# Two-layer trunk: differential attention, gated short convolution, squared-ReLU MLPs, RMS norms

A Trainium2 kernel in Tile, and a series of changes to it. Each change is traced through the code, then its result is given.

Each weight and activation that `product` multiplies is split into a rounded float32r part and a remainder, and `product` adds three TensorE matmuls per K-tile into one PSUM bank. Attention runs head by head: `Attention.run` chooses the next PE step from a cost model, guarded by counters such as `scored`, `turned` and `weighed`, and `manual_schedule` fixes that order for the PE. ScalarE and VectorE evacuate the banks, apply exponentials and norms, and write the next operands, while DMAs on the sync queue move weights and residuals. After attention, `project_out`, `mlp` and `conv_in` work over column chunks, with `later` and `settle` placing each deferred `norm_step` before the code that reads its result. SBUF pools are entered and closed in turn on a left and a right side, and Tile orders engines by the tiles and slots that they share.

## The inputs

The reference program's inputs, by name, type and shape:

~~~text
x: float32 [1, 1024, 1024]
meta_tokens: float32 [16, 1024]
norm_g: float32 [2, 4, 1024]
w_in: float32 [2, 1024, 3072]
w_out: float32 [2, 1024, 1024]
lambda_params: float32 [1, 4, 64]
subln_g: float32 [1, 128]
conv_w: float32 [1, 3, 1024]
w_up: float32 [2, 1024, 4096]
w_down: float32 [2, 4096, 1024]
~~~

## The kernel

This version passes the check below.

~~~python
import math
from contextlib import ExitStack
import concourse.bass as bass
import concourse.tile as tile
from concourse import mybir
from concourse._compat import with_exitstack
from concourse.masks import make_identity
F32 = mybir.dt.float32
F32R = mybir.dt.float32r
AF = mybir.ActivationFunctionType
ALU = mybir.AluOpType
PSUM = bass.MemoryType.PSUM
DRAM = bass.MemoryType.DRAM
P = 128
D = 1024
KC = D // P
SEQ = 1024
META = 16
T0 = SEQ + META
LEAD = META - 2
T1 = T0 - LEAD
HEADS = 8
FF = 4 * D
FB = 4
NB = FF // (FB * P)
EPS = 1e-6
LAM_INIT = 0.8 - 0.6 * math.exp(-0.3 * 0)
MASKED = -3.0e38
CONV_ORDER = [0, 1, 3, 4, 2, 5] + list(range(6, 3 * KC))
REACH = T0 - P
BANKS = {"mm": 3, "s": 2, "t": 2, "o": 1}
E_BUFS = 3
MARGIN = 3.0
SUM_MARGIN = 0.2
S_AHEAD = 3.0
def spans(total, n):
    size = -(-total // n)
    size += size % 2
    return [(a, min(size, total - a)) for a in range(0, total, size)]
@with_exitstack
def trunk(ctx: ExitStack, tc: tile.TileContext, xt, wall, gains, lam_p, subln, convw, out):
    nc = tc.nc
    def pool(name, bufs=1, side="left"):
        return tc.tile_pool(name=name, bufs=bufs, side=side, reuse_waits="tile")
    cst = ctx.enter_context(pool("cst"))
    wp = ctx.enter_context(pool("wp", 2))
    psp = ctx.enter_context(tc.tile_pool(name="psp", bufs=2, space=PSUM))
    drp = ctx.enter_context(tc.tile_pool(name="drp", bufs=1, space=DRAM))
    tc.keep_in_program_order(nc.scalar.preload_act_table_set("natural_log_exp_and_others"))
    minus = cst.tile([P, P], F32, name="minus")
    nc.vector.memset(minus, -1.0)
    eps_t = cst.tile([P, 1], F32, name="eps_t")
    nc.vector.memset(eps_t, EPS)
    g = cst.tile([P, 64], F32, name="g")
    cw = cst.tile([P, 24], F32, name="cw")
    def gain(layer, which, c):
        i = (layer * 4 + which) * KC + c
        return g[:, i : i + 1]
    on_dram = drp.tile([HEADS, 2, P, T1], F32, name="on_dram")
    res_dram = [drp.tile([P, KC, T1], F32, name=f"res_dram{i}") for i in range(3)]
    taken = [0]
    wpools = [wp]
    def weights(eng=None, spare=None):
        i = taken[0]
        taken[0] += 1
        src = spare or wpools[i // 2 % len(wpools)]
        raw = (wp if spare else src).tile([P, 1024], F32, tag="w_raw", name=f"w_raw{i}", bufs=1)
        nc.sync.dma_start(raw, wall[i])
        hi = src.tile([P, 1024], F32R, tag="w_hi", name=f"w_hi{i}")
        nc.scalar.copy(hi, raw)
        lo = src.tile([P, 1024], F32R, tag="w_lo", name=f"w_lo{i}")
        (eng or nc.vector).tensor_sub(lo, raw, hi.bitcast(F32))
        return hi, lo
    count = [0]
    def bank(tag, name):
        count[0] += 1
        return psp.tile([P, 512], F32, tag=tag, name=f"{name}_{count[0]}", bufs=BANKS[tag])
    ROUND = ["mm", "s", "t", "mm", "s", "t", "mm"]
    turn = [0]
    def any_bank(name):
        turn[0] += 1
        return bank(ROUND[turn[0] % len(ROUND)], name)
    def product(ps, w, hi, lo, w0, ks, cols):
        wh, wl = w
        n, last = 0, 3 * len(ks) - 1
        for j, k in enumerate(ks):
            a, b = w0 + j * P, w0 + (j + 1) * P
            for lhs, rhs in ((wh, hi), (wh, lo), (wl, hi)):
                nc.tensor.matmul(ps, lhs[:, a:b], rhs(k, cols), start=n == 0, stop=n == last)
                n += 1
    def rsqrt_mean(tp, ps, dst, n, dim):
        q = tp.tile([P, n], F32, tag="q", name=f"q_{count[0]}")
        nc.scalar.activation(dst, ps, AF.Ln, scale=-1.0 / dim, bias=eps_t)
        nc.scalar.activation(dst, dst, AF.Exp, scale=-0.5)
        nc.scalar.activation(q, dst, AF.Square, scale=(0.5 / dim) ** 0.5)
        nc.vector.scalar_tensor_tensor(q, ps, -dim * EPS, q, ALU.add, ALU.mult)
        nc.vector.scalar_tensor_tensor(dst, q, 1.5, dst, ALU.add, ALU.mult)
    def total(sss, n):
        ps = bank("o", "sum")[:, :n]
        for i, ss in enumerate(sss):
            nc.tensor.matmul(ps, minus, ss, start=i == 0, stop=i == len(sss) - 1)
        return ps
    def add_square(tp, ss, src, first, n, eng=None, tag="sq"):
        if first:
            nc.scalar.activation(ss, src, AF.Square)
        else:
            sq = tp.tile([P, n], F32, tag=tag, name=f"sq_{count[0]}", bufs=2)
            nc.scalar.activation(sq, src, AF.Square)
            (eng or nc.gpsimd).tensor_add(ss, ss, sq)
    hp = ctx.enter_context(ExitStack())
    hpool = hp.enter_context(pool("hpool", side="right"))
    HH = hpool.tile([P, KC, T0], F32R, name="HH")
    HL = hpool.tile([P, KC, T0], F32R, name="HL")
    def hh(k, cols):
        return HH[:, k, cols[0] : cols[0] + cols[1]]
    def hl(k, cols):
        return HL[:, k, cols[0] : cols[0] + cols[1]]
    with pool("att") as att, tc.manual_schedule(engines={mybir.EngineType.PE}):
        with pool("xin", side="right") as xin:
            x = xin.tile([P, KC, T0], F32, name="x")
            cut = spans(T0, 3)
            def load(z, parts):
                c0, n = cut[z]
                step = KC // parts
                for c in range(0, KC, step):
                    nc.sync.dma_start(x[:, c : c + step, c0 : c0 + n], xt[:, c : c + step, c0 : c0 + n])
            load(0, 4)
            attention = Attention(tc, att, bank, weights, rsqrt_mean, total, HH, HL, on_dram)
            attention.first_weights(xin)
            nc.sync.dma_start(g, gains)
            load(1, 2)
            load(2, 2)
            nc.sync.dma_start(cw, convw)
            attention.constants(lam_p, subln)
            for z, (c0, n) in enumerate(cut):
                s = slice(c0, c0 + n)
                ss = xin.tile([P, n], F32, tag="xss", name=f"xss{z}", bufs=2)
                for c in range(KC):
                    add_square(xin, ss, x[:, c, s], c == 0, n, None if z == 1 else nc.vector, tag="sq1" if z == 1 else "sq")
                rs = xin.tile([P, n], F32, tag="xrs", name=f"xrs{c0}", bufs=2)
                rsqrt_mean(xin, total([ss], n), rs, n, D)
                for c in range(KC):
                    nc.vector.scalar_tensor_tensor(x[:, c, s], x[:, c, s], gain(0, 0, c), rs, ALU.mult, ALU.mult)
                    nc.scalar.copy(HH[:, c, s], x[:, c, s])
                    eng = nc.gpsimd if z and c % 2 else nc.vector
                    eng.tensor_sub(HL[:, c, s], x[:, c, s], HH[:, c, s].bitcast(F32))
                attention.project((1, 4, 9)[z])
        with pool("soft", side="right") as soft:
            attention.run(soft)
    for h in range(HEADS - 1):
        for t, H in ((0, HH), (1, HL)):
            nc.sync.dma_start(H[:, h, :T1].bitcast(F32), on_dram[h, t])
    sp = ctx.enter_context(pool("sp", 3))
    wpools.append(ctx.enter_context(pool("wx", 2)))
    def stat(name):
        return sp.tile([P, T1], F32, tag="stat", name=name)
    pending = []
    clock = [0.0]
    def later(us, cols, step, fn):
        pending.append((clock[0] + us, cols, step, fn))
    def run_due(due):
        while True:
            hit = [p for p in pending if due(p)]
            if not hit:
                return
            pending.remove(hit[0])
            hit[0][3]()
    def spent(matmuls, n):
        clock[0] += matmuls * (n + 7) / 2400
        run_due(lambda p: p[0] <= clock[0])
    def settle(step, cols):
        a, b = cols[0], cols[0] + cols[1]
        run_due(lambda p: p[2] <= step and p[1][0] < b and a < p[1][0] + p[1][1])
    def norm_step(tp, layer, which, m, mss, cols, res_in, res_out, nxt, H, L, ssn, wait):
        c0, n = cols
        s = slice(c0, c0 + n)
        def close():
            rsqrt_mean(tp, total([ssn[:, s]], n), ssn[:, s], n, D)
        def add():
            rs = mss[:, s]
            rsqrt_mean(tp, total([rs], n), rs, n, D)
            for c4 in range(0, KC, 4):
                cs = slice(c4, c4 + 4)
                st = tp.tile([P, 4, n], F32, tag="st", name=f"st_{count[0]}_{c4}", bufs=2)
                nc.sync.dma_start(st, res_in(cs, s))
                for c in range(c4, c4 + 4):
                    nc.vector.scalar_tensor_tensor(m[:, c, s], m[:, c, s], gain(layer, which, c), rs,
                                                   ALU.mult, ALU.mult)
                    eng = nc.gpsimd if nxt is None and c % 3 == 1 else nc.vector
                    eng.tensor_add(m[:, c, s], m[:, c, s], st[:, c - c4])
                    if nxt is None:
                        continue
                    gn = gain(nxt[0], nxt[1], c)
                    nc.scalar.activation(H[:, c, s], m[:, c, s], AF.Copy, scale=gn)
                    nc.vector.scalar_tensor_tensor(L[:, c, s], m[:, c, s], gn, H[:, c, s].bitcast(F32),
                                                   ALU.mult, ALU.subtract)
                    add_square(tp, ssn[:, s], m[:, c, s], c == 0, n, tag="sqn")
                nc.sync.dma_start(res_out(cs, s), m[:, cs, s])
            if nxt is not None:
                later(wait[1], cols, 1, close)
        later(wait[0], cols, 0, add)
    def project_out(tp, hi, lo, m, mss, chunks, after):
        for ms in [[0], [1], [2], [3], [4, 5, 6, 7]]:
            ws = [weights() for _ in ms]
            for cols in chunks:
                c0, n = cols
                s = slice(c0, c0 + n)
                for mi, w in zip(ms, ws):
                    ps = any_bank("mo")[:, :n]
                    product(ps, w, hi, lo, 0, range(KC), cols)
                    nc.scalar.copy(m[:, mi, s], ps)
                    add_square(tp, mss[:, s], m[:, mi, s], mi == 0, n)
                    if mi == KC - 1:
                        after(cols)
                    spent(3 * KC, n)
    def mlp(tp, fp, hi, lo, rs, target, head, chunks, tail, after):
        for b in range(NB):
            fh, fl = [], []
            for i in range(FB):
                fh.append(fp.tile([P, T1], F32R, tag="fh", name=f"fh_{b}_{i}", bufs=FB))
                fl.append(fp.tile([P, T1], F32R, tag="fl", name=f"fl_{b}_{i}", bufs=FB))
            for group in [list(range(FB))] if b == 0 else [[i] for i in range(FB)]:
                ws = [weights() for _ in group]
                for cols in head if b == 0 else chunks:
                    c0, n = cols
                    s = slice(c0, c0 + n)
                    for i, w in zip(group, ws):
                        ps = any_bank("up")[:, :n]
                        settle(0, cols)
                        product(ps, w, hi, lo, 0, range(KC), cols)
                        settle(1, cols)
                        r = fp.tile([P, n], F32, tag="r", name=f"r_{count[0]}", bufs=2)
                        nc.vector.scalar_tensor_tensor(r, ps, 0.0, rs[:, s], ALU.max, ALU.mult)
                        nc.scalar.activation(r, r, AF.Square)
                        nc.vector.tensor_copy(fh[i][:, s], r)
                        nc.vector.tensor_sub(fl[i][:, s], r, fh[i][:, s].bitcast(F32))
                        spent(3 * KC, n)
            last = b == NB - 1
            if b == 0:
                acc, ass = target()
            for group in [[0, 1, 2, 3]] if last else [[0], [1], [2], [3]]:
                ws = [weights() for _ in group]
                for cols in tail if last else chunks:
                    c0, n = cols
                    s = slice(c0, c0 + n)
                    for gi, w in zip(group, ws):
                        for half in range(2):
                            mi = 2 * gi + half
                            ps = any_bank("dn")[:, :n]
                            product(ps, w, lambda k, c: fh[k][:, c[0] : c[0] + c[1]],
                                    lambda k, c: fl[k][:, c[0] : c[0] + c[1]], half * FB * P, range(FB), cols)
                            if b == 0:
                                nc.scalar.copy(acc[:, mi, s], ps)
                            else:
                                nc.vector.tensor_add(acc[:, mi, s], acc[:, mi, s], ps)
                            if last:
                                add_square(tp, ass[:, s], acc[:, mi, s], mi == 0, n)
                                if mi == KC - 1:
                                    after(cols, acc, ass)
                            spent(3 * FB, n)
    cut0 = spans(T1, 3)
    conv_pool = ctx.enter_context(ExitStack())
    with pool("mlp0", 2) as mp:
        m = mp.tile([P, KC, T1], F32, tag="m", name="m0", bufs=1)
        mss, ssn = stat("mss0"), stat("ssn0")
        project_out(mp, hh, hl, m, mss, cut0, lambda cols: norm_step(
            mp, 0, 1, m, mss, cols, lambda c, s: xt[:, c, s.start + LEAD : s.stop + LEAD],
            lambda c, s: res_dram[0][:, c, s], (0, 2), HH, HL, ssn, (0, 15)))
        held = {}
        def target0():
            held["rs1"] = stat("rs1")
            return mp.tile([P, KC, T1], F32, tag="m", name="acc0", bufs=1), stat("ass0")
        with pool("ff0") as fp:
            mlp(mp, fp, hh, hl, ssn, target0, cut0, cut0, cut0, lambda cols, acc, ass: norm_step(
                mp, 0, 3, acc, ass, cols, lambda c, s: res_dram[0][:, c, s], lambda c, s: res_dram[1][:, c, s],
                (1, 0), HH, HL, held["rs1"], (0, 15)))
        rs1 = held["rs1"]
        cp = conv_pool.enter_context(pool("conv", 2, "right"))
        rsq = stat("rsq")
        cgs, ys = [], []
        def conv_in(group):
            ws = [weights() for _ in group]
            for cols in cut0:
                settle(0, cols)
                c0, n = cols
                s = slice(c0, c0 + n)
                y0, yn = (c0 - 2, n) if c0 else (0, n - 2)
                sy = slice(y0, y0 + yn)
                for (c, part), w in zip(group, ws):
                    ps = any_bank(part + "g")
                    if part == "c":
                        if c0 == 0:
                            cgs.append(cp.tile([P, T1], F32, tag="cg", name=f"cg{c}"))
                            ys.append(cp.tile([P, SEQ], F32, tag="y", name=f"y{c}"))
                        product(ps[:, :n], w, hh, hl, 0, range(KC), cols)
                        nc.scalar.copy(cgs[c][:, s], ps[:, :n])
                    elif part == "u":
                        cg, y = cgs[c], ys[c]
                        product(ps[:, :n], w, hh, hl, 0, range(KC), cols)
                        settle(1, cols)
                        if c == 0:
                            nc.vector.tensor_mul(rsq[:, s], rs1[:, s], rs1[:, s])
                        nc.vector.tensor_mul(cg[:, s], cg[:, s], ps[:, :n])
                        nc.vector.tensor_mul(cg[:, s], cg[:, s], rsq[:, s])
                        nc.scalar.activation(y[:, sy], cg[:, sy], AF.Copy, scale=cw[:, c : c + 1])
                        for j in (1, 2):
                            nc.vector.scalar_tensor_tensor(y[:, sy], cg[:, y0 + j : y0 + j + yn],
                                                           cw[:, j * KC + c : j * KC + c + 1], y[:, sy],
                                                           ALU.mult, ALU.add)
                        nc.vector.tensor_mul(y[:, sy], y[:, sy], rs1[:, y0 + 2 : y0 + 2 + yn])
                    else:
                        y = ys[c]
                        product(ps[:, :yn], w, hh, hl, 0, range(KC), (y0 + 2, yn))
                        nc.vector.tensor_mul(y[:, sy], y[:, sy], ps[:, :yn])
                        nc.scalar.copy(YH[:, c, sy], y[:, sy])
                        nc.vector.tensor_sub(YL[:, c, sy], y[:, sy], YH[:, c, sy].bitcast(F32))
                    spent(3 * KC, n)
        conv_in([(0, "c"), (0, "u"), (1, "c"), (1, "u")])
    yp = ctx.enter_context(pool("ypool"))
    YH = yp.tile([P, KC, SEQ], F32R, name="YH")
    YL = yp.tile([P, KC, SEQ], F32R, name="YL")
    def yh(k, cols):
        return YH[:, k, cols[0] : cols[0] + cols[1]]
    def yl(k, cols):
        return YL[:, k, cols[0] : cols[0] + cols[1]]
    for job in [(0, "b"), (1, "b")] + [(c, part) for c in range(2, KC) for part in "cub"]:
        conv_in([job])
    conv_pool.close()
    hp.close()
    cut1 = spans(SEQ, 2)
    with pool("mlp1", 2, "right") as mp:
        m = mp.tile([P, KC, SEQ], F32, tag="m", name="m1", bufs=1)
        mss, ssn = stat("mss1"), stat("ssn1")
        fine = spans(SEQ, 3)
        project_out(mp, yh, yl, m, mss, fine, lambda cols: norm_step(
            mp, 1, 1, m, mss, cols, lambda c, s: res_dram[1][:, c, s.start + 2 : s.stop + 2],
            lambda c, s: res_dram[2][:, c, s], (1, 2), YH, YL, ssn, (0, 15)))
        def target1():
            return mp.tile([P, KC, SEQ], F32, tag="m", name="acc1", bufs=1), stat("ass1")
        with pool("ff1", side="right") as fp:
            mlp(mp, fp, yh, yl, ssn, target1, fine, cut1, spans(SEQ, 4), lambda cols, acc, ass: norm_step(
                mp, 1, 3, acc, ass, cols, lambda c, s: res_dram[2][:, c, s], lambda c, s: out[:, c, s],
                None, None, None, None, (0, 0)))
        settle(1, (0, SEQ))
class Attention:
    def __init__(self, tc, att, bank, weights, rsqrt_mean, total, HH, HL, on_dram):
        nc = tc.nc
        self.nc, self.att, self.bank, self.weights = nc, att, bank, weights
        self.rsqrt_mean, self.total, self.HH, self.HL, self.on_dram = rsqrt_mean, total, HH, HL, on_dram
        self.ident = att.tile([P, P], F32, name="ident")
        make_identity(nc, self.ident)
        self.G = att.tile([P, T0], F32, name="G")
        nc.gpsimd.iota(self.G, [[1, T0]], base=-REACH, channel_multiplier=-1, allow_small_or_imprecise_dtypes=True)
        nc.gpsimd.affine_select(self.G, self.G, [[-1, T0]], ALU.is_ge, MASKED, base=REACH, channel_multiplier=1)
        self.first16 = att.tile([P, 1], F32, name="first16")
        nc.vector.memset(self.first16, 0.0)
        nc.vector.memset(self.first16[:META], 1.0)
        self.a_meta = att.tile([P, P], F32, name="a_meta")
        nc.vector.memset(self.a_meta, 0.0)
        self.heads = [{} for _ in range(HEADS)]
        self.pe = self.dve = self.act = 0.0
        self.products_done = 0
        self.mm_free = [0.0] * BANKS["mm"]
        self.fill = self.projections()
        self.more = True
    def first_weights(self, spare):
        self.ws = {}
        for part in "qkv":
            self.ws[part] = self.weights(self.nc.gpsimd, spare if part == "v" else None)
    def constants(self, lam_p, subln):
        nc, att = self.nc, self.att
        lv = att.tile([P, 4, 64], F32, name="lv")
        nc.sync.dma_start(lv, lam_p.to_broadcast((P, 256)).rearrange("p (a b) -> p a b", a=4))
        lj = att.tile([P, 64], F32, name="lj")
        ls = att.tile([P, 2], F32, name="ls")
        for i in range(2):
            nc.vector.tensor_mul(lj, lv[:, 2 * i], lv[:, 2 * i + 1])
            nc.vector.reduce_sum(ls[:, i : i + 1], lj, axis=mybir.AxisListType.X)
        nc.scalar.activation(ls, ls, AF.Exp)
        self.nlam = att.tile([P, 1], F32, name="nlam")
        nc.vector.tensor_sub(self.nlam, ls[:, 1:2], ls[:, 0:1])
        nc.vector.tensor_scalar_add(self.nlam, self.nlam, -LAM_INIT)
        self.gs = att.tile([P, 1], F32, name="gs")
        nc.sync.dma_start(self.gs, subln)
        nc.vector.tensor_scalar_mul(self.gs, self.gs, 1.0 - LAM_INIT)
    def on_act(self, cols, at, ops=1):
        cost = ops * 0.2 + cols * 0.00083
        self.act = max(self.act, self.pe) + cost
        return max(self.act, at + cost)
    def on_dve(self, cols, at, ops=1):
        cost = ops * 0.1 + cols * 0.00104
        self.dve = max(self.dve, self.pe) + cost
        return max(self.dve, at + cost)
    def projections(self):
        nc, cut = self.nc, spans(T0, 3)
        for h in range(HEADS):
            order = [(part, z) for part in "qkv" for z in range(3)]
            if h == 0:
                order.sort(key=lambda pz: pz[1])
            ws = {} if h else self.ws
            for part, z in order:
                yield h, part, z
                if z == 0:
                    if h:
                        ws[part] = self.weights(nc.gpsimd)
                    self.allocate(h, part)
                wh, wl = ws[part]
                c0, n = cut[z]
                s = slice(c0, c0 + n)
                ps = self.bank("mm", part)[:, :n]
                self.mm_free.sort()
                self.pe = max(self.pe, self.mm_free[0])
                for k in range(KC):
                    a = slice(k * P, (k + 1) * P)
                    nc.tensor.matmul(ps, wh[:, a], self.HH[:, k, s], start=k == 0, stop=False)
                    nc.tensor.matmul(ps, wh[:, a], self.HL[:, k, s], start=False, stop=False)
                    nc.tensor.matmul(ps, wl[:, a], self.HH[:, k, s], start=False, stop=k == KC - 1)
                    self.pe += 3 * (n + 7) / 2400
                    if k < KC - 1:
                        yield None
                self.mm_free[0] = self.settle(h, part, s, ps, n)
                self.products_done += 1
    def allocate(self, h, part):
        H, att = self.heads[h], self.att
        if part == "v":
            H["vt"] = att.tile([P, T0], F32, tag="vt", name=f"vt{h}")
        for t in {"q": ["Q"], "k": ["KH", "KL"], "v": []}[part]:
            H[t] = [att.tile([P, T0], F32R, tag=f"{t}{i}", name=f"{t}{i}_{h}", bufs=2) for i in range(2)]
    def settle(self, h, part, s, ps, n):
        nc, H = self.nc, self.heads[h]
        if part == "v":
            nc.scalar.copy(H["vt"][:, s], ps)
            done = self.on_act(n, self.pe)
            H["v"] = done
            return done
        qs = 64 ** -0.5 * 2.0 ** (h + 1)
        half = [slice(0, 64), slice(64, 128)]
        for i in range(2):
            own, other = half[i], half[1 - i]
            if part == "q":
                Q = H["Q"][i]
                nc.scalar.activation(Q[own, s], ps[own], AF.Copy, scale=qs)
                nc.vector.scalar_tensor_tensor(Q[other, s], ps[own], qs, Q[own, s].bitcast(F32),
                                               ALU.mult, ALU.subtract)
            else:
                KH, KL = H["KH"][i], H["KL"][i]
                nc.scalar.copy(KH[own, s], ps[own])
                nc.vector.tensor_sub(KL[own, s], ps[own], KH[own, s].bitcast(F32))
                for K in (KH, KL):
                    nc.sync.dma_start(K[other, s].bitcast(F32), K[own, s].bitcast(F32))
            done = self.on_dve(n, self.on_act(n, self.pe))
        H[part] = done + (3.0 if part == "k" else 0.3)
        return done
    def can_fill(self):
        if self.ahead is None:
            return self.more
        h, part, z = self.ahead
        if part in "qk":
            return self.scored >= (h - 1) * 9
        return self.turned_v >= h
    def step(self):
        try:
            self.ahead = next(self.fill)
        except StopIteration:
            self.more, self.ahead = False, None
    def project(self, products):
        self.ahead = None
        while self.products_done < products:
            self.step()
    def run(self, soft):
        nc = self.nc
        self.soft = soft
        self.scored = 0
        self.turned = 0
        self.turned_v = 0
        self.summed = 0
        self.weighed = 0
        blocks = [(h, i) for h in range(HEADS) for i in range(-1, 8)]
        ready = {}
        a_ready = 0.0
        s_free, t_free, o_free = [0.0] * BANKS["s"], [0.0] * BANKS["t"], 0.0
        steps = iter(())
        pieces, groups, vgroups = [], [], []
        pair_done = None
        A = {}
        while True:
            options = []
            if pair_done is not None:
                options.append((pair_done[0], 0, "sum"))
            if self.weighed < 4 * HEADS:
                h, pair = divmod(self.weighed, 4)
                if self.turned >= h * 9 + 2 * pair + 3 and self.turned_v > h and pair_done is None and not groups:
                    options.append((max(a_ready, o_free, self.heads[h]["v_ready"]), 1, "pv"))
            if not groups and self.turned < self.scored:
                h, i = blocks[self.turned]
                if self.weighed >= 4 * h + max(i, 0) // 2:
                    groups = self.groups(h, i)
            if groups:
                options.append((max(ready[self.turned], min(t_free)), 2, "turn"))
            h = self.turned_v
            if not vgroups and h < HEADS and self.weighed >= 4 * h and self.complete(h, "v"):
                self.heads[h]["V"] = [self.att.tile([P, 9, P], F32R, tag=t, name=f"{t}{h}") for t in ("VH", "VL")]
                vgroups = [(h, 0, 1), (h, 1, 4), (h, 5, 4)]
            if vgroups:
                options.append((max(self.heads[h]["v"], min(t_free)), 3, "values"))
            if not pieces and self.scored < len(blocks):
                h, i = blocks[self.scored]
                if self.scored - self.turned < E_BUFS and self.complete(h, "k"):
                    pieces = self.pieces(h, i)
            if pieces:
                options.append((max(min(s_free), self.heads[pieces[0][0]]["k"], self.dve - S_AHEAD), 4, "score"))
            if self.more and self.can_fill():
                options.append((0.0, 5, "fill"))
            if not options:
                break
            now = [o for o in options if o[0] <= self.pe]
            what = min(now, key=lambda o: o[1]) if now else min(options)
            self.pe = max(self.pe, what[0])
            what = what[2]
            if what == "fill":
                self.step()
            elif what == "score":
                s_free.sort()
                s_free[0] = self.score(*pieces.pop(0))
                if not pieces:
                    ready[self.scored] = self.weigh(*blocks[self.scored])
                    self.scored += 1
            elif what == "turn":
                t_free.sort()
                a_ready = t_free[0] = self.turn(*groups.pop(0))
                if not groups:
                    self.turned += 1
            elif what == "values":
                t_free.sort()
                t_free[0] = self.values(*vgroups.pop(0))
                if not vgroups:
                    self.turned_v += 1
            elif what == "pv":
                pair_done = self.product(*divmod(self.weighed, 4))
                self.weighed += 1
            else:
                o_free = self.close(*pair_done[1:])
                pair_done = None
    def complete(self, h, part):
        return self.products_done >= 9 * h + (9 if h == 0 else {"q": 3, "k": 6, "v": 9}[part])
    def pieces(self, h, i):
        q0, rows, ext = (0, META, META) if i < 0 else (META + i * P, P, META + (i + 1) * P)
        H, soft = self.heads[h], self.soft
        H["E"] = [soft.tile([P, T0], F32, tag=f"E{c}", name=f"E{c}_{h}_{q0}", bufs=(E_BUFS, 2)[c]) for c in range(2)]
        H["a"] = H.get("a", {})
        H["a"][i] = self.a_meta if i < 0 else H["E"][0]
        H["sums"] = soft.tile([P, 2], F32, tag="sums", name=f"sums{h}_{q0}", bufs=2)
        H["mn"] = [soft.tile([P, 4], F32, tag=f"mn{c}", name=f"mn{c}_{h}_{q0}", bufs=2) for c in range(2)]
        parts = spans(ext, -(-ext // 512))
        return [(h, q0, rows, ext, c, z, p0, n, z == len(parts) - 1)
                for c in range(2) for z, (p0, n) in enumerate(parts)]
    def score(self, h, q0, rows, ext, c, z, p0, n, last):
        nc, H = self.nc, self.heads[h]
        e, mns = H["E"][c], H["mn"][c]
        ps = self.bank("s", "s")[:, :n]
        lhs = H["Q"][c][:, q0 : q0 + P]
        nc.tensor.matmul(ps, lhs, H["KH"][c][:, p0 : p0 + n], start=True, stop=False)
        nc.tensor.matmul(ps, lhs, H["KL"][c][:, p0 : p0 + n], start=False, stop=True)
        self.pe += 2 * (n + 7) / 2400
        off = REACH - q0 + p0
        mn = mns[:rows, z : z + 1]
        nc.vector.tensor_tensor_reduce(
            out=e[:rows, p0 : p0 + n], in0=ps[:rows], in1=self.G[:rows, off : off + n], scale=-(2.0 ** -(h + 1)),
            scalar=3.0e38 if z == 0 else mns[:rows, z - 1 : z], op0=ALU.add, op1=ALU.min, accum_out=mn)
        done = self.on_dve(n, self.pe)
        if last:
            nc.scalar.activation(e[:rows, :ext], e[:rows, :ext], AF.Exp, scale=-1.0, bias=mn,
                                 accum_out=H["sums"][:rows, c : c + 1])
            H["exp"] = self.on_act(ext, done)
        return done
    def weigh(self, h, i):
        q0, rows, ext = (0, META, META) if i < 0 else (META + i * P, P, META + (i + 1) * P)
        nc, H = self.nc, self.heads[h]
        E, sums = H["E"], H["sums"]
        rc = self.soft.tile([P, 2], F32, tag="rc", name=f"rc{h}_{q0}", bufs=2)
        nc.vector.reciprocal(rc[:rows], sums[:rows])
        nc.vector.tensor_mul(rc[:rows, 1:2], rc[:rows, 1:2], self.nlam[:rows])
        nc.scalar.activation(E[0][:rows, :ext], E[0][:rows, :ext], AF.Copy, scale=rc[:rows, 0:1])
        dst = self.a_meta[:META, :META] if i < 0 else E[0][:, :ext]
        nc.vector.scalar_tensor_tensor(dst, E[1][:rows, :ext], rc[:rows, 1:2], E[0][:rows, :ext], ALU.mult, ALU.add)
        return self.on_dve(ext, self.on_act(ext, self.on_dve(0, H["exp"], 2))) + MARGIN
    def groups(self, h, i):
        pair = max(i, 0) // 2
        lead = META if pair == 0 else 0
        H = self.heads[h]
        if i < 0 or (i % 2 == 0 and i > 0):
            nch, ncols = 2 * pair + 3, lead + 2 * P
            H["A"] = [self.soft.tile([P, nch, ncols], F32R, tag=t, name=f"{t}{h}_{pair}") for t in ("AH", "AL")]
        if i < 0:
            return [(h, i, [0], 0, META)]
        return [(h, i, list(range(j, min(j + 4, i + 2))), lead + i % 2 * P, P) for j in range(0, i + 2, 4)]
    def turn(self, h, i, chunks, col, width):
        nc, H = self.nc, self.heads[h]
        AH, AL = H["A"]
        src = H["a"][i]
        ps = self.bank("t", "tr")
        for z, j in enumerate(chunks):
            at = META + (j - 1) * P if j else 0
            nc.tensor.transpose(ps[:, z * P : (z + 1) * P], src[:, at : at + P], self.ident)
        j0, nj = chunks[0], len(chunks)
        self.pe += nj * 0.11
        s = ps[:, : nj * P].rearrange("p (a b) -> p a b", a=nj)[:, :, :width]
        ah = AH[:, j0 : j0 + nj, col : col + width]
        nc.scalar.copy(ah, s)
        nc.vector.tensor_sub(AL[:, j0 : j0 + nj, col : col + width], s, ah.bitcast(F32))
        return self.on_dve(nj * width, self.on_act(nj * width, self.pe))
    def values(self, h, j0, nj):
        nc, H = self.nc, self.heads[h]
        vt, (VH, VL) = H["vt"], H["V"]
        ps = self.bank("t", "vtr")
        for j in range(j0, j0 + nj):
            at = META + (j - 1) * P if j else 0
            nc.tensor.transpose(ps[:, (j - j0) * P : (j - j0 + 1) * P], vt[:, at : at + P], self.ident)
            self.pe += 0.11
        src = ps[:, : nj * P]
        vh = VH[:, j0 : j0 + nj].rearrange("p a b -> p (a b)")
        vl = VL[:, j0 : j0 + nj].rearrange("p a b -> p (a b)")
        if j0 == 0:
            nc.scalar.activation(vh, src, AF.Copy, scale=self.first16)
            nc.vector.scalar_tensor_tensor(vl, src, self.first16, vh.bitcast(F32), ALU.mult, ALU.subtract)
        else:
            nc.scalar.copy(vh, src)
            nc.vector.tensor_sub(vl, src, vh.bitcast(F32))
        H["v_ready"] = self.on_dve(nj * P, self.on_act(nj * P, self.pe))
        return H["v_ready"]
    def product(self, h, pair):
        nc, H = self.nc, self.heads[h]
        (VH, VL), (AH, AL) = H["V"], H["A"]
        lead = META if pair == 0 else 0
        ncols, nch = lead + 2 * P, 2 * pair + 3
        po = self.bank("o", "po")
        for j in range(nch):
            a0 = 0 if j == 0 else lead if j < nch - 1 else lead + P
            for z, (v, a) in enumerate(((VH, AH), (VH, AL), (VL, AH))):
                nc.tensor.matmul(po[:, a0:ncols], v[:, j], a[:, j, a0:ncols],
                                 start=j == 0 and z == 0, stop=j == nch - 1 and z == 2)
                self.pe += 0.11
        skip = LEAD if pair == 0 else 0
        n = ncols - skip
        o = self.soft.tile([P, 272], F32, tag="o", name=f"o{h}_{pair}")[:, :n]
        nc.scalar.copy(o, po[:, skip:ncols])
        sq = self.soft.tile([P, 272], F32, tag="osq", name=f"osq{h}_{pair}")[:, :n]
        nc.scalar.activation(sq, o, AF.Square)
        return self.on_act(2 * n, self.pe, 2) + SUM_MARGIN, h, pair, o, sq, n
    def close(self, h, pair, o, sq, n):
        nc, soft = self.nc, self.soft
        rs = soft.tile([P, 272], F32, tag="ors", name=f"ors{h}_{pair}")[:, :n]
        ps = self.total([sq], n)
        self.pe += 0.45
        self.rsqrt_mean(soft, ps, rs, n, P)
        free = self.on_dve(n, self.on_act(3 * n, self.pe, 3))
        nc.vector.scalar_tensor_tensor(o, o, self.gs, rs, ALU.mult, ALU.mult)
        t0 = 0 if pair == 0 else META - LEAD + 2 * P * pair
        if h == HEADS - 1:
            oh, ol = self.HH[:, h, t0 : t0 + n], self.HL[:, h, t0 : t0 + n]
        else:
            oh = soft.tile([P, 272], F32R, tag="oh", name=f"oh{h}_{pair}")[:, :n]
            ol = soft.tile([P, 272], F32R, tag="ol", name=f"ol{h}_{pair}")[:, :n]
        nc.scalar.copy(oh, o)
        nc.vector.tensor_sub(ol, o, oh.bitcast(F32))
        self.on_dve(n, self.on_act(n, self.on_dve(2 * n, free, 2)))
        if h < HEADS - 1:
            nc.sync.dma_start(self.on_dram[h, 0][:, t0 : t0 + n], oh.bitcast(F32))
            nc.sync.dma_start(self.on_dram[h, 1][:, t0 : t0 + n], ol.bitcast(F32))
        return free
def lay_out(i):
    import numpy as np
    x, meta = np.asarray(i["x"]), np.asarray(i["meta_tokens"])
    w_in, w_out, w_up, w_down = (np.asarray(i[k]) for k in ("w_in", "w_out", "w_up", "w_down"))
    xt = np.concatenate([meta, x[0]], axis=0).T.reshape(KC, P, T0).transpose(1, 0, 2)
    def tiles(w):
        k, m = w.shape
        return w.reshape(k // P, P, m // P, P).transpose(2, 1, 0, 3)
    def full(w):
        return tiles(w).reshape(-1, P, D)
    def mlp(layer):
        up = full(w_up[layer])
        parts = []
        for b in range(NB):
            parts.append(up[b * FB : (b + 1) * FB])
            dn = tiles(w_down[layer][b * FB * P : (b + 1) * FB * P])
            parts.append(dn.reshape(KC // 2, 2, P, FB * P).transpose(0, 2, 1, 3).reshape(KC // 2, P, D))
        return parts
    q, k, v = (full(w_in[0][:, n * D : (n + 1) * D]) for n in range(3))
    b, c, u = (full(w_in[1][:, n * D : (n + 1) * D]) for n in range(3))
    wall = [np.stack([q, k, v], axis=1).reshape(-1, P, D), full(w_out[0]), *mlp(0),
            np.stack([c, u, b], axis=1).reshape(-1, P, D)[CONV_ORDER], full(w_out[1]), *mlp(1)]
    return {
        "xt": xt,
        "wall": np.concatenate(wall, axis=0),
        "gains": np.asarray(i["norm_g"]).reshape(2 * 4 * KC, P).T,
        "lam_p": np.asarray(i["lambda_params"]).reshape(1, 256),
        "subln": np.asarray(i["subln_g"]).reshape(1, P).T,
        "convw": np.asarray(i["conv_w"])[0].reshape(3 * KC, P).T,
    }
def kernel(**inputs):
    import numpy as np
    import concourse.bacc as bacc
    from concourse.bass_utils import run_bass_kernel_spmd
    nc = bacc.Bacc("TRN2", target_bir_lowering=False, num_devices=1)
    arrays, args = {}, []
    for name, a in lay_out(inputs).items():
        a = np.ascontiguousarray(a)
        arrays[f"in_{name}"] = a
        args.append(nc.dram_tensor(f"in_{name}", a.shape, mybir.dt.from_np(a.dtype), kind="ExternalInput").ap())
    out = nc.dram_tensor("out", (P, KC, SEQ), F32, kind="ExternalOutput").ap()
    with tile.TileContext(nc, schedule_with_timeline_sim=True) as tc:
        trunk(tc, *args, out)
    got = run_bass_kernel_spmd(nc, [arrays], core_ids=[0]).results[0]["out"]
    return np.ascontiguousarray(np.asarray(got).transpose(2, 1, 0).reshape(1, SEQ, D))
~~~

## The check

Each version is built for the chip and then run in the instruction-level simulator with its race detector on. The run must end, and the outputs must be finite and agree with the reference within bounds. A version can fail by a data race (a PSUM bank conflict among them), a semaphore race, a deadlock, NaN or inf, wrong values, a read of memory that it has not written, or a refusal by the build. The simulator fills memory that was never written with NaN and refuses most reads of bytes that still belong to an earlier tile. Tile gives a tile its slot at its first write; tiles of one tag take their slots in the order in which the code first writes them, while other ready work may be reordered; a deadlock over slots is found when the kernel is built.

## Change 1, to the kernel above

This one passes the check and is taken as given; a later change starts from it.

~~~diff
--- before.py
+++ after.py
@@ -171,6 +171,18 @@
     def settle(step, cols):
         a, b = cols[0], cols[0] + cols[1]
         run_due(lambda p: p[2] <= step and p[1][0] < b and a < p[1][0] + p[1][1])
+    def last_step(tp, layer, which, m, sss, cols, res_in, res_out, parts):
+        c0, n = cols
+        s = slice(c0, c0 + n)
+        rs = tp.tile([P, n], F32, tag="lrs", name=f"lrs_{c0}", bufs=2)
+        st = tp.tile([P, KC, n], F32, tag="st", name=f"st_{count[0]}", bufs=2)
+        nc.sync.dma_start(st, res_in(slice(0, KC), s))
+        rsqrt_mean(tp, total(sss, n), rs, n, D)
+        for a, b, eng in parts:
+            cs = slice(a, b)
+            eng.tensor_mul(m[:, cs, s], m[:, cs, s], rs[:, None, :].to_broadcast((P, b - a, n)))
+            eng.tensor_add(m[:, cs, s], m[:, cs, s], st[:, cs])
+            nc.sync.dma_start(res_out(cs, s), m[:, cs, s])
     def norm_step(tp, layer, which, m, mss, cols, res_in, res_out, nxt, H, L, ssn, wait):
         c0, n = cols
         s = slice(c0, c0 + n)
@@ -213,7 +225,7 @@
                     if mi == KC - 1:
                         after(cols)
                     spent(3 * KC, n)
-    def mlp(tp, fp, hi, lo, rs, target, head, chunks, tail, after):
+    def mlp(tp, fp, hi, lo, rs, target, head, chunks, tail, after, final=False):
         for b in range(NB):
             fh, fl = [], []
             for i in range(FB):
~~~

## Change 2, on top of change 1

~~~diff
--- before.py
+++ after.py
@@ -28,11 +28,19 @@
 MASKED = -3.0e38
 CONV_ORDER = [0, 1, 3, 4, 2, 5] + list(range(6, 3 * KC))
 REACH = T0 - P
-BANKS = {"mm": 3, "s": 2, "t": 2, "o": 1}
+BANKS = {"mm": 2, "s": 3, "t": 2, "o": 1}
 E_BUFS = 3
-MARGIN = 3.0
+MARGIN = 1.5
 SUM_MARGIN = 0.2
-S_AHEAD = 3.0
+ACT_OP = 0.3
+DVE_OP = 0.1
+K_LAG = 5.0
+V_LAG = 0.0
+PV_LAG = 1.0
+ORDER = {"sum": 0, "pv": 1, "turn": 2, "values": 3, "score": 4, "fill": 5}
+S_AHEAD = 2.0
+TAIL = [320, 256, 256, 192]
+PARTS = lambda nc: ([(0, 4, nc.vector), (4, 8, nc.vector)], [(0, 1, nc.gpsimd), (1, 4, nc.vector), (4, 8, nc.vector)])
 def spans(total, n):
     size = -(-total // n)
     size += size % 2
@@ -248,6 +256,7 @@
                         nc.vector.tensor_sub(fl[i][:, s], r, fh[i][:, s].bitcast(F32))
                         spent(3 * KC, n)
             last = b == NB - 1
+            sqs = []
             if b == 0:
                 acc, ass = target()
             for group in [[0, 1, 2, 3]] if last else [[0], [1], [2], [3]]:
@@ -266,8 +275,17 @@
                             else:
                                 nc.vector.tensor_add(acc[:, mi, s], acc[:, mi, s], ps)
                             if last:
-                                add_square(tp, ass[:, s], acc[:, mi, s], mi == 0, n)
-                                if mi == KC - 1:
+                                if final and cols == tail[-1] and mi >= KC - 2:
+                                    sq = tp.tile([P, n], F32, tag="lsq", name=f"lsq{mi}", bufs=2)
+                                    nc.scalar.activation(sq, acc[:, mi, s], AF.Square)
+                                    sqs.append(sq)
+                                else:
+                                    add_square(tp, ass[:, s], acc[:, mi, s], mi == 0, n)
+                                if final:
+                                    nc.scalar.activation(acc[:, mi, s], acc[:, mi, s], AF.Copy, scale=gain(1, 3, mi))
+                                    if mi == KC - 1:
+                                        after(cols, acc, [ass[:, s], *sqs])
+                                elif mi == KC - 1:
                                     after(cols, acc, ass)
                             spent(3 * FB, n)
     cut0 = spans(T1, 3)
@@ -350,9 +368,10 @@
         def target1():
             return mp.tile([P, KC, SEQ], F32, tag="m", name="acc1", bufs=1), stat("ass1")
         with pool("ff1", side="right") as fp:
-            mlp(mp, fp, yh, yl, ssn, target1, fine, cut1, spans(SEQ, 4), lambda cols, acc, ass: norm_step(
-                mp, 1, 3, acc, ass, cols, lambda c, s: res_dram[2][:, c, s], lambda c, s: out[:, c, s],
-                None, None, None, None, (0, 0)))
+            ends = [sum(TAIL[:i]) for i in range(len(TAIL))]
+            mlp(mp, fp, yh, yl, ssn, target1, fine, cut1, list(zip(ends, TAIL)), lambda cols, acc, sss: last_step(
+                mp, 1, 3, acc, sss, cols, lambda c, s: res_dram[2][:, c, s], lambda c, s: out[:, c, s],
+                PARTS(nc)[cols[0] == ends[-1]]), True)
         settle(1, (0, SEQ))
 class Attention:
     def __init__(self, tc, att, bank, weights, rsqrt_mean, total, HH, HL, on_dram):
@@ -396,11 +415,11 @@
         nc.sync.dma_start(self.gs, subln)
         nc.vector.tensor_scalar_mul(self.gs, self.gs, 1.0 - LAM_INIT)
     def on_act(self, cols, at, ops=1):
-        cost = ops * 0.2 + cols * 0.00083
+        cost = ops * ACT_OP + cols * 0.00083
         self.act = max(self.act, self.pe) + cost
         return max(self.act, at + cost)
     def on_dve(self, cols, at, ops=1):
-        cost = ops * 0.1 + cols * 0.00104
+        cost = ops * DVE_OP + cols * 0.00104
         self.dve = max(self.dve, self.pe) + cost
         return max(self.dve, at + cost)
     def projections(self):
@@ -461,7 +480,7 @@
                 for K in (KH, KL):
                     nc.sync.dma_start(K[other, s].bitcast(F32), K[own, s].bitcast(F32))
             done = self.on_dve(n, self.on_act(n, self.pe))
-        H[part] = done + (3.0 if part == "k" else 0.3)
+        H[part] = done + (K_LAG if part == "k" else 0.3)
         return done
     def can_fill(self):
         if self.ahead is None:
@@ -498,31 +517,31 @@
         while True:
             options = []
             if pair_done is not None:
-                options.append((pair_done[0], 0, "sum"))
+                options.append((pair_done[0], ORDER["sum"], "sum"))
             if self.weighed < 4 * HEADS:
                 h, pair = divmod(self.weighed, 4)
                 if self.turned >= h * 9 + 2 * pair + 3 and self.turned_v > h and pair_done is None and not groups:
-                    options.append((max(a_ready, o_free, self.heads[h]["v_ready"]), 1, "pv"))
+                    options.append((max(a_ready + PV_LAG, o_free, self.heads[h]["v_ready"] + PV_LAG), ORDER["pv"], "pv"))
             if not groups and self.turned < self.scored:
                 h, i = blocks[self.turned]
                 if self.weighed >= 4 * h + max(i, 0) // 2:
                     groups = self.groups(h, i)
             if groups:
-                options.append((max(ready[self.turned], min(t_free)), 2, "turn"))
+                options.append((max(ready[self.turned], min(t_free)), ORDER["turn"], "turn"))
             h = self.turned_v
             if not vgroups and h < HEADS and self.weighed >= 4 * h and self.complete(h, "v"):
                 self.heads[h]["V"] = [self.att.tile([P, 9, P], F32R, tag=t, name=f"{t}{h}") for t in ("VH", "VL")]
                 vgroups = [(h, 0, 1), (h, 1, 4), (h, 5, 4)]
             if vgroups:
-                options.append((max(self.heads[h]["v"], min(t_free)), 3, "values"))
+                options.append((max(self.heads[h]["v"] + V_LAG, min(t_free)), ORDER["values"], "values"))
             if not pieces and self.scored < len(blocks):
                 h, i = blocks[self.scored]
                 if self.scored - self.turned < E_BUFS and self.complete(h, "k"):
                     pieces = self.pieces(h, i)
             if pieces:
-                options.append((max(min(s_free), self.heads[pieces[0][0]]["k"], self.dve - S_AHEAD), 4, "score"))
+                options.append((max(min(s_free), self.heads[pieces[0][0]]["k"], self.dve - S_AHEAD), ORDER["score"], "score"))
             if self.more and self.can_fill():
-                options.append((0.0, 5, "fill"))
+                options.append((0.0, ORDER["fill"], "fill"))
             if not options:
                 break
             now = [o for o in options if o[0] <= self.pe]
~~~

The change rebalances `BANKS`, retunes the attention cost model and lags, and ends the second `mlp` with `last_step` over the uneven `TAIL` chunks. Two things are to be checked: whether the eight-row `st` tiles, `lrs` and `lsq` fit in SBUF beside `ff1` and `ypool`, and whether the PE order from `Attention.run` lets every bank and tile be released before its next use.

Pool `ff1` is entered while `cst`, `wp`, `sp`, `wx`, `ypool` and `mlp1` are open. With slots rounded to 32 bytes per partition, `cst` takes 896 bytes, `wp` and `wx` 20,480 each, three `stat` slots 12,384, and `YH` with `YL` 65,536: 119,776 together. In `mlp1`, `m` takes 32,768, and two slots each of `sq`, `q` and `sqn` at 342 columns take 8,256. A tag's slots have the size of its largest tile; `[P, KC, n]` at `n` = 320 is 10,240 bytes, so two `st` slots take 20,480. `lrs` adds 2,560 and `lsq` 1,536, which makes 65,600.

The Trainium skill's SBUF page leaves about 208 KiB of each partition, 212,992 bytes, so about 27,616 remain. `ff1` holds eight `fh` and `fl` slots of 4,128 and two `r` slots of 2,048: 37,120. The pool is about 9,504 bytes short.

In `Attention.run` the lags and `ORDER` alter only times and priorities. Guards such as `self.scored - self.turned < E_BUFS` stand, so that place holds, but the pool cannot be placed.

Verdict: the build refuses it.

Result: the version was refused by the build.

~~~text
ValueError: Not enough space for pool "ff1" with 36.25 kb per partition, max_allocated=0 in MemoryType.SB. There was 26.8125 kb per partition left
  Pool allocated at kernel.py:370
  line 744, in kernel: trunk(tc, *args, out)
~~~

## Change 3, to the kernel above

~~~diff
--- before.py
+++ after.py
@@ -28,11 +28,19 @@
 MASKED = -3.0e38
 CONV_ORDER = [0, 1, 3, 4, 2, 5] + list(range(6, 3 * KC))
 REACH = T0 - P
-BANKS = {"mm": 3, "s": 2, "t": 2, "o": 1}
+BANKS = {"mm": 2, "s": 3, "t": 2, "o": 1}
 E_BUFS = 3
-MARGIN = 3.0
+MARGIN = 1.5
 SUM_MARGIN = 0.2
-S_AHEAD = 3.0
+ACT_OP = 0.3
+DVE_OP = 0.1
+K_LAG = 5.0
+V_LAG = 0.0
+PV_LAG = 1.0
+ORDER = {"sum": 0, "pv": 1, "turn": 2, "values": 3, "score": 4, "fill": 5}
+S_AHEAD = 2.0
+TAIL = [320, 256, 256, 192]
+PARTS = lambda nc: ([(0, 4, nc.vector), (4, 8, nc.vector)], [(0, 1, nc.gpsimd), (1, 4, nc.vector), (4, 8, nc.vector)])
 def spans(total, n):
     size = -(-total // n)
     size += size % 2
~~~

The change moves one PSUM bank from `mm` to `s`, lowers `MARGIN` and `S_AHEAD`, and adds several module constants. Two things are to be checked: whether the fixed PE order that `Attention.run` now emits waits on no slot whose release comes later in that order, and whether two `mm` banks suffice for the projections and for the rotation in `ROUND`.

`MARGIN` and `S_AHEAD` enter only the times in `options`; whether a step is offered rests on counters, the open lists and `pair_done`. Scoring block b needs `self.scored - self.turned < E_BUFS`, so block b - 3 has had its transposes emitted and one of the three `E0` slots can come free. The single `AH` and `AL` slots wait for `self.weighed >= 4 * h + max(i, 0) // 2`, `VH` and `VL` for `self.weighed >= 4 * h`, the two `Q`, `KH` and `KL` slots for `self.scored >= (h - 1) * 9`, and `vt` for `self.turned_v >= h`. `pair_done is None` puts each "sum" before the next "pv" in the one `o` bank. In each of these slots the last PE reader is therefore emitted before the next writer.

The banks count 2 + 3 + 2 + 1 = 8 of 2 KiB, all of PSUM. One projection chain is open at a time, and `settle` emits its evacuation before the next starts. `ROUND` has "mm" at positions 0, 3 and 6, so a bank returns after four or six turns, each tile evacuated in its own loop pass. Two banks suffice, and the added constants are read nowhere.

Verdict: it passes the check.

Result: the version passed the check.

## Change 4, on top of change 3

~~~diff
--- before.py
+++ after.py
@@ -39,8 +39,6 @@
 PV_LAG = 1.0
 ORDER = {"sum": 0, "pv": 1, "turn": 2, "values": 3, "score": 4, "fill": 5}
 S_AHEAD = 2.0
-TAIL = [320, 256, 256, 192]
-PARTS = lambda nc: ([(0, 4, nc.vector), (4, 8, nc.vector)], [(0, 1, nc.gpsimd), (1, 4, nc.vector), (4, 8, nc.vector)])
 def spans(total, n):
     size = -(-total // n)
     size += size % 2
@@ -392,11 +390,11 @@
         nc.sync.dma_start(self.gs, subln)
         nc.vector.tensor_scalar_mul(self.gs, self.gs, 1.0 - LAM_INIT)
     def on_act(self, cols, at, ops=1):
-        cost = ops * 0.2 + cols * 0.00083
+        cost = ops * ACT_OP + cols * 0.00083
         self.act = max(self.act, self.pe) + cost
         return max(self.act, at + cost)
     def on_dve(self, cols, at, ops=1):
-        cost = ops * 0.1 + cols * 0.00104
+        cost = ops * DVE_OP + cols * 0.00104
         self.dve = max(self.dve, self.pe) + cost
         return max(self.dve, at + cost)
     def projections(self):
@@ -504,7 +502,7 @@
                 if self.weighed >= 4 * h + max(i, 0) // 2:
                     groups = self.groups(h, i)
             if groups:
-                options.append((max(ready[self.turned], min(t_free)), 2, "turn"))
+                options.append((max(ready[self.turned], min(t_free)), ORDER["turn"], "turn"))
             h = self.turned_v
             if not vgroups and h < HEADS and self.weighed >= 4 * h and self.complete(h, "v"):
                 self.heads[h]["V"] = [self.att.tile([P, 9, P], F32R, tag=t, name=f"{t}{h}") for t in ("VH", "VL")]
~~~

The change deletes `TAIL` and `PARTS`, makes `on_act` and `on_dve` use `ACT_OP` and `DVE_OP`, and takes the priority of "turn" from `ORDER`. Two things are to be checked: whether the PE order chosen under the new cost estimates leaves every `E`, `A` and PSUM slot releasable before its next use, and whether no remaining code refers to the deleted names.

`DVE_OP` is 0.1 and `ORDER["turn"]` is 2, the values that they replace, so only `ACT_OP` at 0.3 alters estimates. Those estimates fill times such as `ready`, `s_free`, `t_free` and `mm_free`, which rank the offered steps or advance `self.pe`. Offers follow counters: `self.scored - self.turned < E_BUFS` emits block b - 3's transposes before block b writes its `E0` tile, and `self.weighed >= 4 * h + max(i, 0) // 2` emits the earlier pair's products before `AH` and `AL` are rewritten. Each PSUM tile's evacuation is traced with its last matmul, into tiles guarded this way, so no bank waits on a later PE step.

The loop stops only without options. Open `pieces`, `groups`, `vgroups` or `pair_done` always offer a step; with none open, the next pair lacks turned blocks, scores, values or projections, and the guard for the first missing one is met by the pairs already weighed and the blocks already turned.

In the version it starts from, `TAIL` and `PARTS` occur only in their definitions. The second `mlp` call passes `spans(SEQ, 4)` and `norm_step`, so nothing refers to a deleted name.

Verdict: it passes the check.

Result: the version passed the check.

## Change 5, on top of change 4

~~~diff
--- before.py
+++ after.py
@@ -39,6 +39,8 @@
 PV_LAG = 1.0
 ORDER = {"sum": 0, "pv": 1, "turn": 2, "values": 3, "score": 4, "fill": 5}
 S_AHEAD = 2.0
+TAIL = [320, 256, 256, 192]
+PARTS = lambda nc: ([(0, 4, nc.vector), (4, 8, nc.vector)], [(0, 1, nc.gpsimd), (1, 4, nc.vector), (4, 8, nc.vector)])
 def spans(total, n):
     size = -(-total // n)
     size += size % 2
@@ -177,6 +179,18 @@
     def settle(step, cols):
         a, b = cols[0], cols[0] + cols[1]
         run_due(lambda p: p[2] <= step and p[1][0] < b and a < p[1][0] + p[1][1])
+    def last_step(tp, layer, which, m, sss, cols, res_in, res_out, parts):
+        c0, n = cols
+        s = slice(c0, c0 + n)
+        rs = tp.tile([P, n], F32, tag="lrs", name=f"lrs_{c0}", bufs=2)
+        st = tp.tile([P, KC, n], F32, tag="st", name=f"st_{count[0]}", bufs=2)
+        nc.sync.dma_start(st, res_in(slice(0, KC), s))
+        rsqrt_mean(tp, total(sss, n), rs, n, D)
+        for a, b, eng in parts:
+            cs = slice(a, b)
+            eng.tensor_mul(m[:, cs, s], m[:, cs, s], rs[:, None, :].to_broadcast((P, b - a, n)))
+            eng.tensor_add(m[:, cs, s], m[:, cs, s], st[:, cs])
+            nc.sync.dma_start(res_out(cs, s), m[:, cs, s])
     def norm_step(tp, layer, which, m, mss, cols, res_in, res_out, nxt, H, L, ssn, wait):
         c0, n = cols
         s = slice(c0, c0 + n)
@@ -219,7 +233,7 @@
                     if mi == KC - 1:
                         after(cols)
                     spent(3 * KC, n)
-    def mlp(tp, fp, hi, lo, rs, target, head, chunks, tail, after):
+    def mlp(tp, fp, hi, lo, rs, target, head, chunks, tail, after, final=False):
         for b in range(NB):
             fh, fl = [], []
             for i in range(FB):
@@ -242,6 +256,7 @@
                         nc.vector.tensor_sub(fl[i][:, s], r, fh[i][:, s].bitcast(F32))
                         spent(3 * KC, n)
             last = b == NB - 1
+            sqs = []
             if b == 0:
                 acc, ass = target()
             for group in [[0, 1, 2, 3]] if last else [[0], [1], [2], [3]]:
@@ -260,8 +275,17 @@
                             else:
                                 nc.vector.tensor_add(acc[:, mi, s], acc[:, mi, s], ps)
                             if last:
-                                add_square(tp, ass[:, s], acc[:, mi, s], mi == 0, n)
-                                if mi == KC - 1:
+                                if final and cols == tail[-1] and mi >= KC - 2:
+                                    sq = tp.tile([P, n], F32, tag="sqn", name=f"sqn_last{mi}", bufs=2)
+                                    nc.scalar.activation(sq, acc[:, mi, s], AF.Square)
+                                    sqs.append(sq)
+                                else:
+                                    add_square(tp, ass[:, s], acc[:, mi, s], mi == 0, n)
+                                if final:
+                                    nc.scalar.activation(acc[:, mi, s], acc[:, mi, s], AF.Copy, scale=gain(1, 3, mi))
+                                    if mi == KC - 1:
+                                        after(cols, acc, [ass[:, s], *sqs])
+                                elif mi == KC - 1:
                                     after(cols, acc, ass)
                             spent(3 * FB, n)
     cut0 = spans(T1, 3)
@@ -344,9 +368,10 @@
         def target1():
             return mp.tile([P, KC, SEQ], F32, tag="m", name="acc1", bufs=1), stat("ass1")
         with pool("ff1", side="right") as fp:
-            mlp(mp, fp, yh, yl, ssn, target1, fine, cut1, spans(SEQ, 4), lambda cols, acc, ass: norm_step(
-                mp, 1, 3, acc, ass, cols, lambda c, s: res_dram[2][:, c, s], lambda c, s: out[:, c, s],
-                None, None, None, None, (0, 0)))
+            ends = [sum(TAIL[:i]) for i in range(len(TAIL))]
+            mlp(mp, fp, yh, yl, ssn, target1, fine, cut1, list(zip(ends, TAIL)), lambda cols, acc, sss: last_step(
+                mp, 1, 3, acc, sss, cols, lambda c, s: res_dram[2][:, c, s], lambda c, s: out[:, c, s],
+                PARTS(nc)[cols[0] == ends[-1]]), True)
         settle(1, (0, SEQ))
 class Attention:
     def __init__(self, tc, att, bank, weights, rsqrt_mean, total, HH, HL, on_dram):
@@ -455,7 +480,7 @@
                 for K in (KH, KL):
                     nc.sync.dma_start(K[other, s].bitcast(F32), K[own, s].bitcast(F32))
             done = self.on_dve(n, self.on_act(n, self.pe))
-        H[part] = done + (3.0 if part == "k" else 0.3)
+        H[part] = done + (K_LAG if part == "k" else 0.3)
         return done
     def can_fill(self):
         if self.ahead is None:
@@ -492,11 +517,11 @@
         while True:
             options = []
             if pair_done is not None:
-                options.append((pair_done[0], 0, "sum"))
+                options.append((pair_done[0], ORDER["sum"], "sum"))
             if self.weighed < 4 * HEADS:
                 h, pair = divmod(self.weighed, 4)
                 if self.turned >= h * 9 + 2 * pair + 3 and self.turned_v > h and pair_done is None and not groups:
-                    options.append((max(a_ready, o_free, self.heads[h]["v_ready"]), 1, "pv"))
+                    options.append((max(a_ready + PV_LAG, o_free, self.heads[h]["v_ready"] + PV_LAG), ORDER["pv"], "pv"))
             if not groups and self.turned < self.scored:
                 h, i = blocks[self.turned]
                 if self.weighed >= 4 * h + max(i, 0) // 2:
@@ -508,15 +533,15 @@
                 self.heads[h]["V"] = [self.att.tile([P, 9, P], F32R, tag=t, name=f"{t}{h}") for t in ("VH", "VL")]
                 vgroups = [(h, 0, 1), (h, 1, 4), (h, 5, 4)]
             if vgroups:
-                options.append((max(self.heads[h]["v"], min(t_free)), 3, "values"))
+                options.append((max(self.heads[h]["v"] + V_LAG, min(t_free)), ORDER["values"], "values"))
             if not pieces and self.scored < len(blocks):
                 h, i = blocks[self.scored]
                 if self.scored - self.turned < E_BUFS and self.complete(h, "k"):
                     pieces = self.pieces(h, i)
             if pieces:
-                options.append((max(min(s_free), self.heads[pieces[0][0]]["k"], self.dve - S_AHEAD), 4, "score"))
+                options.append((max(min(s_free), self.heads[pieces[0][0]]["k"], self.dve - S_AHEAD), ORDER["score"], "score"))
             if self.more and self.can_fill():
-                options.append((0.0, 5, "fill"))
+                options.append((0.0, ORDER["fill"], "fill"))
             if not options:
                 break
             now = [o for o in options if o[0] <= self.pe]
~~~

The change ends the second `mlp` with `last_step`, which loads all eight residual rows into one `st` tile, and applies the new lags and `ORDER` in `Attention`. Two things are to be checked: whether both `sqn` tiles in `sqs` keep their slots until `total` reads them, and whether the enlarged `st` slots and `lrs` fit in SBUF beside `ff1` and `ypool`.

The tag "sqn" has two slots in `mlp1`. Its earlier tiles come from `norm_step` after `project_out`, over the three `fine` chunks, and the `spent` call that follows each `after(cols)` in `project_out` traces them, since `wait[0]` is 0. In the last chunk `mi` = 6 and `mi` = 7 each take one slot, `after` calls `last_step` at once, and no later "sqn" tile is made. Both tiles stay until `total` reads them, so this place holds.

`st` is now `[P, KC, n]`; at `n` = 320 one tile is 10,240 bytes per partition and its two slots 20,480. With `m` at 32,768, `sq`, `q` and `sqn` at 8,256 and `lrs` at 2,560, `mlp1` takes 64,064. `cst`, `wp`, `sp`, `wx` and `ypool` hold 896 + 20,480 + 12,384 + 20,480 + 65,536 = 119,776.

The Trainium skill's SBUF page gives about 208 KiB usable, 212,992 bytes, which leaves about 29,152. `ff1` needs eight slots of 4,128 for `fh` and `fl` and two of 2,048 for `r`, 37,120, so it misses by about 7,968 bytes and cannot be allocated.

Verdict: the build refuses it.

Result: the version was refused by the build.

~~~text
ValueError: Not enough space for pool "ff1" with 36.25 kb per partition, max_allocated=0 in MemoryType.SB. There was 28.3125 kb per partition left
  Pool allocated at kernel.py:370
  line 744, in kernel: trunk(tc, *args, out)
~~~
